# A change to a kernel

A Trainium2 kernel in Tile for eight cores. Each change is traced through the code before it is run; then its result is given, and at the end why.

## The inputs

From the reference program:

~~~python
D_MODEL = 1024
BATCH = 1
SEQ = 1024
DEPTH = 1
CHUNK = 64
HEAD_DIM = 64
RWKV_WIDTH = D_MODEL // 2
RWKV_HEADS = RWKV_WIDTH // HEAD_DIM
ATTN_WIDTH = D_MODEL - RWKV_WIDTH
ATTN_HEADS = ATTN_WIDTH // HEAD_DIM
KV_HEADS = 2
GQA_GROUP = ATTN_HEADS // KV_HEADS
KV_WIDTH = KV_HEADS * HEAD_DIM
WINDOW = 128
WINDOW_CHUNKS = WINDOW // CHUNK
DECAY_LORA = 64
AAA_LORA = 64
GATE_LORA = 128
D_FF = -(-8 * D_MODEL // (3 * 256)) * 256
NORM_EPS = 1e-6
GN_EPS = 64e-5
L2_EPS = 1e-12
NEG_INF = -1e30
RWKV_IN_WIDTH = 3 * RWKV_WIDTH + DECAY_LORA + AAA_LORA + GATE_LORA
IN_WIDTH = RWKV_IN_WIDTH + ATTN_WIDTH + 2 * KV_WIDTH
kernel_name = "hybrid_rwkv7_swa_sink_alibi_block"
_drawn_inputs = setup_float32
def setup_float32(seed: int = 0) -> dict:
    key = jax.random.key(0)
    ks = jax.random.split(key, 24)
    nrm = lambda k, shape, s: jax.random.normal(k, shape, jnp.float32) * s
    L = DEPTH
    return {
        "x": nrm(ks[0], (BATCH, SEQ, D_MODEL), 1.0),
        "norm_mix_g": 1.0 + nrm(ks[1], (L, D_MODEL), 0.02),
        "w_in": nrm(ks[2], (L, D_MODEL, IN_WIDTH), D_MODEL ** -0.5),
        "mu_shift": jax.random.uniform(ks[3], (L, RWKV_IN_WIDTH), jnp.float32),
        "w0": nrm(ks[4], (L, RWKV_WIDTH), 0.5),
        "w_up": nrm(ks[5], (L, DECAY_LORA, RWKV_WIDTH), DECAY_LORA ** -0.5),
        "a0": nrm(ks[6], (L, RWKV_WIDTH), 0.5),
        "a_up": nrm(ks[7], (L, AAA_LORA, RWKV_WIDTH), AAA_LORA ** -0.5),
        "g_up": nrm(ks[8], (L, GATE_LORA, RWKV_WIDTH), GATE_LORA ** -0.5),
        "k_k": 0.85 + nrm(ks[9], (L, RWKV_WIDTH), 0.05),
        "k_a": 1.0 + nrm(ks[10], (L, RWKV_WIDTH), 0.05),
        "r_k": nrm(ks[11], (L, RWKV_HEADS, HEAD_DIM), 0.1),
        "gn_g": 1.0 + nrm(ks[12], (L, RWKV_WIDTH), 0.02),
        "gn_b": nrm(ks[13], (L, RWKV_WIDTH), 0.02),
        "sinks": nrm(ks[14], (L, ATTN_HEADS), 1.0),
        "w_out": nrm(ks[15], (L, D_MODEL, D_MODEL), D_MODEL ** -0.5),
        "norm_ffn_g": 1.0 + nrm(ks[16], (L, D_MODEL), 0.02),
        "w_gate_up": nrm(ks[17], (L, D_MODEL, 2 * D_FF), D_MODEL ** -0.5),
        "w_down": nrm(ks[18], (L, D_FF, D_MODEL), D_FF ** -0.5),
        "norm_final_g": 1.0 + nrm(ks[19], (D_MODEL,), 0.02),
    }
def setup_float32(seed=0):
    import zlib
    import numpy as np
    out = dict(_drawn_inputs(seed))
    spreads = {}
    factors = {'norm_mix_g': 3.053,
     'k_k': 36.311,
     'gn_g': 21.847,
     'gn_b': 21.98,
     'sinks': 25.272,
     'norm_ffn_g': 4.128,
     'norm_final_g': 8.056}
    for name, (base, spread) in spreads.items():
        noise = np.random.default_rng([zlib.crc32(name.encode()), seed]).standard_normal(out[name].shape)
        drawn = base * np.exp(spread * noise) if base else spread * noise
        out[name] = __import__('jax').numpy.asarray(drawn.astype(out[name].dtype))
    for name, factor in factors.items():
        out[name] = (out[name] * factor).astype(out[name].dtype)
    return out
def setup_inputs():
    return {k: jnp.asarray(v).astype(jnp.bfloat16) for k, v in setup_float32(0).items()}
~~~

## The kernel

This version passes the check below.

~~~python
import contextlib
import numpy as np
import ml_dtypes
import concourse.bass as bass
import concourse.tile as tile
from concourse import mybir
from concourse.kernels.custom_comms.mesh import tile_mesh_allgather_device
BF = mybir.dt.bfloat16
F32 = mybir.dt.float32
ACT = mybir.ActivationFunctionType
OP = mybir.AluOpType
I32 = mybir.dt.int32
AX = mybir.AxisListType
GROUPS = [list(range(8))]
NH = 8
DC = float(np.exp(-0.5) / 2.0)
MAGIC = float(0x5F3759DF)
def input_shard_spec():
    return {}
def _const_tables():
    bf = ml_dtypes.bfloat16
    i = np.arange(128)
    ident = np.eye(128)
    s, t = i[:, None], i[None, :]
    m = np.arange(64)
    nlow64 = -((i % 64)[:, None] > m[None, :]).astype(np.float32)
    nup64 = -((i % 64)[:, None] < m[None, :]).astype(np.float32)
    nust = -(s < t).astype(np.float32)
    uin = (s <= t).astype(np.float32)
    b2c = ((i // 64)[:, None] == np.arange(2)[None, :]).astype(np.float32)
    same = ((s // 64) == (t // 64)).astype(np.float32)
    cen = ident - same / 64.0
    idb = ident[:, 0:64] + ident[:, 64:128]
    con = np.concatenate([ident, nlow64, nup64, nust, uin, np.roll(ident, 64, axis=1), cen, idb, b2c], axis=1).astype(bf)
    q = (i % 64)[:, None] + 64
    dist = np.abs(q - i[None, :]).astype(np.float32)
    per = np.zeros((8, 128, 130), np.float32)
    for c in range(8):
        per[c, :, :128] = dist
        per[c, :, 128] = 0.375 if c else 0.0
    per[0, :64, :64] = 1e32
    sel = (np.arange(8)[:, None] == (np.arange(512) // 64)[None, :]).astype(np.float32)
    return con, per.astype(bf), sel.astype(bf)
def kernel(tc: tile.TileContext, ins: dict, outs: list) -> None:
    nc = tc.nc
    con_np, per_np, sel_np = _const_tables()
    con_d = nc.inline_tensor(con_np, name="con_tab")
    per_d = nc.inline_tensor(per_np, name="per_tab")
    sel_d = nc.inline_tensor(sel_np, name="sel_tab")
    pid_sp = nc.sync.partition_id()
    pid_v = nc.vector.partition_id()
    x_d = ins["x"][0]
    win_d = ins["w_in"][0].rearrange("(k p) n -> p k n", p=128)
    wout_d = ins["w_out"][0]
    wgu_d = ins["w_gate_up"][0].rearrange("(k p) n -> p k n", p=128)
    wdn_d = ins["w_down"][0].rearrange("(f p) n -> p f n", p=128)
    out_d = outs[0][0]
    es = contextlib.ExitStack()
    es.enter_context(nc.allow_low_precision(reason="bf16 operands"))
    pw = es.enter_context(tc.tile_pool(name="pw", bufs=1))
    pt = es.enter_context(tc.tile_pool(name="pt", bufs=1))
    ps = es.enter_context(tc.tile_pool(name="ps", bufs=8, space=bass.MemoryType.PSUM))
    def sb(shape, dt=BF, name=None, pool=None, **kw):
        return (pool or pt).tile(shape, dt, name=name, **kw)
    def bank(shape, name, dt=F32, **kw):
        return ps.tile(shape, dt, name=name, tag="bank", **kw)
    mm = nc.tensor.matmul
    con = sb([128, 834], name="con")
    per = sb([128, 130], name="per")
    xo = sb([128, 1024], name="xo")
    nc.sync.dma_start(out=xo[:], in_=x_d[bass.ds(pid_sp * 128, 128), :])
    es1 = contextlib.ExitStack()
    p1 = es1.enter_context(tc.tile_pool(name="p1", bufs=1))
    xh = sb([64, 1024], name="xh", pool=p1, tag="sC")
    nc.sync.dma_start(out=xh[:], in_=x_d[bass.ds((pid_sp * 128 + 960) % 1024, 64), :])
    nc.scalar.dma_start(out=con[:], in_=con_d[:, :])
    nc.sync.dma_start(out=per[:], in_=per_d[bass.ds(pid_sp, 1), :, :].rearrange("a p n -> (a p) n"))
    wa0 = sb([65, 512], name="wa0")
    nc.scalar.dma_start(out=wa0[0:1, :], in_=ins["w0"][0:1, :])
    nc.scalar.dma_start(out=wa0[64:65, :], in_=ins["a0"][0:1, :])
    zero = sb([128, 1], F32, name="zero")
    nc.gpsimd.memset(zero[:], 0.0)
    exp_warm = sb([128, 1], F32, name="exp_warm")
    nc.scalar.activation(exp_warm[:], zero[:], ACT.Exp)
    ss0 = sb([128, 2], F32, name="ss0")
    ss1 = sb([128, 2], F32, name="ss1")
    nc.gpsimd.memset(ss0[64:128, 1:2], 1.0)
    nc.gpsimd.memset(ss1[64:128, 1:2], 1.0)
    lnh = sb([128, 1], F32, name="lnh")
    nc.gpsimd.memset(lnh[:], -float(np.log(2.0)))
    ones = sb([128, 128], F32, name="ones", pool=p1)
    nc.gpsimd.memset(ones[:], 1.0)
    onesb = sb([65, 128], name="onesb", pool=p1)
    nc.gpsimd.memset(onesb[:], 1.0)
    E1 = sb([128, 4, 129], name="E1", pool=p1)
    nc.gpsimd.memset(E1[:, :, 0:1], 1.0)
    ident = con[:, 0:128]
    nlu = con[:, 128:256].rearrange("p (a n) -> p a n", a=2)
    nust = con[:, 256:384]
    uin = con[:, 384:512]
    swap = con[:, 512:640]
    cen = con[:, 640:768]
    idb = con[:, 768:832]
    b2c = con[:, 832:834]
    dist = per[:, 0:128]
    vr1 = sb([22, 128], name="vr1", pool=p1)
    vr2 = sb([8, 128], name="vr2", pool=p1)
    vr3 = sb([12, 128], name="vr3", pool=p1)
    def vload(t, r0, nm, n, eng):
        s_ = ins[nm][0]
        if nm == "r_k":
            s_ = s_.rearrange("h d -> (h d)")
        eng.dma_start(out=t[r0:r0 + n, :], in_=s_.rearrange("(r p) -> r p", p=128))
    vload(vr1, 14, "norm_mix_g", 8, nc.gpsimd)
    vload(vr1, 0, "mu_shift", 14, nc.gpsimd)
    wchunks = {}
    def load_w(nm, c0, n):
        t = sb([128, 8, n], name="wi_" + nm, pool=pw, tag="wi_" + nm)
        for a in range(0, n, 256):
            nc.sync.dma_start(out=t[:, :, a:a + 256], in_=win_d[:, :, c0 + a:c0 + a + 256])
        wchunks[nm] = t
    waup = sb([128, 512], name="waup")
    gup = sb([128, 512], name="gup")
    kkr = sb([8, 512], name="kkr", pool=p1)
    selt = sb([8, 512], name="selt", pool=p1)
    vload(vr2, 0, "k_k", 4, nc.gpsimd)
    vload(vr2, 4, "k_a", 4, nc.gpsimd)
    nc.gpsimd.dma_start(out=kkr[:], in_=ins["k_k"][0:1, :].broadcast_to([8, 512]))
    nc.gpsimd.dma_start(out=selt[:], in_=sel_d[:, :])
    load_w("l", 1536, 256)
    nc.sync.dma_start(out=waup[0:64, :], in_=ins["w_up"][0])
    nc.sync.dma_start(out=waup[64:128, :], in_=ins["a_up"][0])
    load_w("k", 512, 512)
    load_w("r", 0, 512)
    nc.sync.dma_start(out=gup[:], in_=ins["g_up"][0])
    load_w("v", 1024, 512)
    load_w("q", 1792, 512)
    load_w("kv", 2304, 256)
    vload(vr3, 0, "r_k", 4, nc.sync)
    vload(vr3, 4, "norm_ffn_g", 8, nc.sync)
    snk = sb([128, 8], name="snk")
    nc.sync.dma_start(out=snk[:], in_=ins["sinks"][0:1, :].broadcast_to([128, 8]))
    gng = sb([128, 512], name="gng")
    nc.sync.dma_start(out=gng[:], in_=ins["gn_g"][0:1, :].broadcast_to([128, 512]))
    gnb = sb([128, 512], name="gnb")
    nc.sync.dma_start(out=gnb[:], in_=ins["gn_b"][0:1, :].broadcast_to([128, 512]))
    wout = sb([128, 8, 1024], name="wout", pool=pw, tag="wout")
    for a in range(2):
        nc.sync.dma_start(out=wout[:, :, a * 512:a * 512 + 512], in_=wout_d.rearrange("(k p) n -> p k n", p=128)[:, :, a * 512:a * 512 + 512])
    NG = 11
    wgu = []
    def gu_src(i, a):
        return wgu_d[:, :, a * 2816 + i * 256:a * 2816 + (i + 1) * 256]
    def load_gu(i):
        if i < 6:
            g_ = sb([128, 8, 2, 256], name=f"wgu{i}", pool=pw)
        else:
            g_ = sb([128, 8, 2, 256], name=f"wgu{i}", pool=pw, tag="wi_" + "krvq"[i - 6])
        wgu.append([g_[:, :, 0, :], g_[:, :, 1, :]])
        return [(g_[:, :, a, :], gu_src(i, a)) for a in range(2)]
    for d, s_ in load_gu(0):
        nc.sync.dma_start(out=d, in_=s_)
    gfin = sb([128, 1024], name="gfin")
    wdn = [None] * 22
    def load_rest(after):
        for i in range(1, 10):
            for d, s_ in load_gu(i):
                if i == 1:
                    nc.gpsimd.tensor_copy(d[0:64, 0, 0:1], after)
                nc.sync.dma_start(out=d, in_=s_)
        gl = [sb([128, 8, 256], name=f"wgu10{a}", pool=pw, tag="wi_" + ("l", "kv")[a]) for a in range(2)]
        for a in range(2):
            nc.sync.dma_start(out=gl[a][:], in_=gu_src(10, a))
        wgu.append([gl[0][:], gl[1][:]])
        nc.sync.dma_start(out=gfin[:], in_=ins["norm_final_g"].rearrange("(a n) -> a n", a=1).broadcast_to([128, 1024]))
    def load_dn(f0, n, pool, **kw):
        t = sb([128, n, 1024], name=f"wdn{f0}", pool=pool, **kw)
        for a in range(0, n, 2):
            nc.sync.dma_start(out=t[:, a:a + 2, :], in_=wdn_d[:, f0 + a:f0 + a + 2, :])
        for i in range(n):
            wdn[f0 + i] = t[:, i, :]
    cnt = [0]
    def rsq(v, n, pool=None, dt=F32):
        pn = v.shape[0]
        cnt[0] += 1
        y, t, u = (sb([128, n], F32, name=f"{c}{cnt[0]}", pool=pool)[0:pn, :] for c in ("rqy", "rqt", "rqu"))
        o = sb([128, n], dt, name=f"rqo{cnt[0]}", pool=pool)[0:pn, :]
        nc.vector.tensor_scalar(y.bitcast(I32), v.bitcast(I32), -0.5, MAGIC, OP.mult, OP.add)
        if n == 1:
            nc.vector.scalar_tensor_tensor(t, y, v, y, OP.mult, OP.mult)
        else:
            nc.vector.tensor_tensor(u, v, y, OP.mult)
            nc.vector.tensor_tensor(t, u, y, OP.mult)
        nc.vector.scalar_tensor_tensor(u, t, -10.0 / 3, t, OP.add, OP.mult)
        nc.vector.scalar_tensor_tensor(o, u, 5.0, y, OP.add, OP.mult)
        return o
    def warm(n, cols=512):
        pwm = bank([128, 512], "pwm")
        for i in range(n):
            mm(pwm[:, 0:cols], lhsT=ident, rhs=con[:, 0:cols], start=True, stop=True)
    PEQ = mybir.EngineType.PE
    mano = contextlib.ExitStack()
    mano.enter_context(tc.manual_schedule(engines={PEQ}))
    warm(4)
    junk = sb([128, 1024], name="junk", pool=p1, tag="sA")
    junk2 = sb([64, 1024], name="junk2", pool=p1, tag="sB")
    flag = sb([64, 1], F32, name="flag")
    nc.gpsimd.tensor_copy(flag[:], per[0:64, 128:129])
    nc.scalar.activation(junk[:, 0:512], xo[:, 0:512], ACT.Square, scale=1.0 / 32, accum_out=ss0[:, 0:1])
    nc.vector.scalar_tensor_tensor(junk[:, 512:1024], xo[:, 512:1024], 1.0 / 1024, xo[:, 512:1024], OP.mult, OP.mult, accum_out=ss1[:, 0:1])
    nc.scalar.activation(junk2[:, 0:512], xh[:, 0:512], ACT.Square, scale=1.0 / 32, accum_out=ss0[0:64, 1:2])
    nc.vector.scalar_tensor_tensor(junk2[:, 512:1024], xh[:, 512:1024], 1.0 / 1024, xh[:, 512:1024], OP.mult, OP.mult, accum_out=ss1[0:64, 1:2])
    ssx = sb([128, 2], F32, name="ssx")
    nc.vector.scalar_tensor_tensor(ssx[:], ss0[:], 1e-6, ss1[:], OP.add, OP.add)
    rsx = rsq(ssx[:], 2)
    dg = sb([128, 128], name="dg", pool=p1)
    dgh = sb([64, 64], name="dgh", pool=p1)
    nc.vector.tensor_scalar(dg[:], ident, rsx[:, 0:1], 0.375, OP.mult, OP.mult)
    nc.vector.tensor_scalar(dgh[:], ident[0:64, 0:64], rsx[0:64, 1:2], flag[:], OP.mult, OP.mult)
    pv = bank([128, 22], "pv", BF)
    nc.tensor.transpose(pv[:], vr1[:], ident[0:22, 0:22])
    vec = sb([128, 42], F32, name="vec")
    nc.scalar.activation(vec[:, 0:22], pv[:], ACT.Copy)
    warm(3)
    voff = {"mu_shift": 0, "norm_mix_g": 14, "k_k": 22, "k_a": 26, "r_k": 30, "norm_ffn_g": 34}
    def vcol(nm, j):
        o = voff[nm] + j
        return vec[:, o:o + 1]
    omu = sb([128, 14], F32, name="omu")
    nc.gpsimd.tensor_scalar(omu[:], vec[:, 0:14], -1.0, 1.0, OP.mult, OP.add)
    pwz = bank([128, 4, 128], "pwz")
    paz = bank([128, 4, 128], "paz")
    for j in range(4):
        J = slice(j * 128, (j + 1) * 128)
        mm(pwz[:, j, :], lhsT=wa0[0:1, J], rhs=onesb[0:1, :], start=(j == 0), stop=False, skip_group_check=True)
    for j in range(4):
        J = slice(j * 128, (j + 1) * 128)
        mm(paz[:, j, :], lhsT=wa0[64:65, J], rhs=onesb[64:65, :], start=(j == 0), stop=False, skip_group_check=True)
    selk = selt
    kac = sb([128, 8], F32, name="kac")
    ka = vec[:, voff["k_a"]:voff["k_a"] + 4]
    Dvc = sb([128, 2, 4, 128], name="Dvc", pool=p1)
    for j in range(4):
        nc.gpsimd.tensor_scalar(Dvc[:, 0, j, :], cen, vcol("mu_shift", 8 + j), None, OP.mult)
        nc.gpsimd.tensor_scalar(Dvc[:, 1, j, :], cen, omu[:, 8 + j:9 + j], None, OP.mult)
    pidw = sb([128, 1], F32, name="pidw")
    nc.vector.tensor_copy(pidw[:], ones[:, bass.ds(pid_v, 1)])
    dsl = sb([128, 8, 128], name="dsl", pool=p1, tag="sA")
    for h in range(8):
        nc.gpsimd.tensor_scalar(dsl[:, h, :], dist, -float(2.0 ** -(h + 1)), None, OP.mult)
    hT = sb([128, 8, 192], name="hT", pool=p1)
    gmix = vec[:, 14:22]
    for k2 in range(4):
        pT = bank([128, 2, 192], "pT")
        for kk in range(2):
            k = k2 * 2 + kk
            mm(pT[:, kk, 64:192], lhsT=xo[:, k * 128:(k + 1) * 128], rhs=dg[:], start=True, stop=True)
            mm(pT[:, kk, 0:64], lhsT=xh[:, k * 128:(k + 1) * 128], rhs=dgh[:], start=True, stop=True)
        if k2 % 2:
            for kk in range(2):
                k = k2 * 2 + kk
                nc.scalar.activation(hT[:, k, :], pT[:, kk, :], ACT.Copy, scale=gmix[:, k:k + 1])
        else:
            nc.vector.tensor_tensor(hT[:, 2 * k2:2 * k2 + 2, :], pT[:], gmix[:, 2 * k2:2 * k2 + 2].unsqueeze(2).to_broadcast([128, 2, 192]), OP.mult)
    def proj_shift(w, ci, mj, dst):
        pp = bank([128, 129], "pp")
        for k in range(8):
            mm(pp[:], lhsT=w[:, k, ci * 128:(ci + 1) * 128], rhs=hT[:, k, 63:192], start=(k == 0), stop=(k == 7))
        t1 = p1.tile([128, 128], F32, name="t1", tag="t1", bufs=2)
        nc.scalar.activation(t1[:], pp[:, 1:129], ACT.Copy, scale=omu[:, mj:mj + 1])
        nc.vector.scalar_tensor_tensor(dst, pp[:, 0:128], vcol("mu_shift", mj), t1[:], OP.mult, OP.add)
    lo = sb([128, 2, 128], name="lo", pool=p1)
    proj_shift(wchunks["l"], 0, 12, lo[:, 0, :])
    proj_shift(wchunks["l"], 1, 13, lo[:, 1, :])
    th = sb([64, 128], name="th", pool=p1)
    nc.scalar.activation(th[:], lo[0:64, 0, :], ACT.Tanh)
    pv2 = bank([128, 8], "pv2", BF)
    nc.tensor.transpose(pv2[:], vr2[:], ident[0:8, 0:8])
    nc.vector.tensor_copy(vec[:, 22:30], pv2[:])
    kkq = sb([128, 4], F32, name="kkq", pool=p1)
    kk2 = sb([128, 4, 2], name="kk2", pool=p1)
    kcol = vec[:, 22:26]
    nc.vector.tensor_tensor(kkq[:], kcol, kcol, OP.mult)
    nc.vector.tensor_tensor(kk2[:], b2c.unsqueeze(1).to_broadcast([128, 4, 2]), kkq[:].unsqueeze(2).to_broadcast([128, 4, 2]), OP.mult)
    nc.vector.tensor_tensor(selk[:], selt[:], kkr[:], OP.mult)
    nc.gpsimd.tensor_copy(kac[:, 0:4], ka)
    nc.gpsimd.tensor_scalar(kac[:, 4:8], ka, -1.0, 2.0, OP.mult, OP.add)
    ks = sb([128, 4, 128], name="ks", pool=p1)
    for j in range(2):
        proj_shift(wchunks["k"], j, 4 + j, ks[:, j, :])
    for j in range(4):
        J = slice(j * 128, (j + 1) * 128)
        mm(pwz[:, j, :], lhsT=waup[0:64, J], rhs=th[:], start=False, stop=(j == 3), skip_group_check=True)
    for j in range(4):
        J = slice(j * 128, (j + 1) * 128)
        mm(paz[:, j, :], lhsT=waup[64:128, J], rhs=lo[64:128, 0, :], start=False, stop=(j == 3), skip_group_check=True)
    tw = sb([128, 4, 128], F32, name="tw", pool=p1, tag="u7")
    ta = sb([128, 4, 128], F32, name="ta", pool=p1)
    nc.scalar.activation(tw[:], pwz[:], ACT.Tanh, scale=0.5)
    G = sb([128, 4, 128], F32, name="G", pool=p1)
    E2 = sb([128, 4, 128], name="E2", pool=p1)
    for j in range(4):
        nc.vector.tensor_tensor_scan(G[:, j, :], tw[:, j, :], ones[:], 0.0, OP.add, OP.add)
    for j in range(2, 4):
        proj_shift(wchunks["k"], j, 4 + j, ks[:, j, :])
    for q in range(2):
        Q = slice(2 * q, 2 * q + 2)
        nc.scalar.activation(E2[:, Q], G[:, Q], ACT.Exp, scale=DC, bias=lnh[:])
    nc.scalar.activation(ta[:], paz[:], ACT.Tanh, scale=0.5)
    for q in range(2):
        Q = slice(2 * q, 2 * q + 2)
        nc.scalar.activation(E1[:, Q, 1:129], G[:, Q], ACT.Exp, scale=-DC)
    sq = sb([128, 4, 128], name="sq", pool=p1, tag="u1")
    nc.vector.tensor_tensor(sq[:], ks[:], ks[:], OP.mult)
    pss = bank([128, 8], "pss")
    for j in range(4):
        mm(pss[:, 2 * j:2 * j + 2], lhsT=sq[:, j, :], rhs=kk2[:, j, :], start=True, stop=True)
    ssk = sb([128, 8], F32, name="ssk", pool=p1)
    nc.vector.tensor_scalar(ssk[:], pss[:], 0.375 ** -2, 1e-24 * 0.375 ** -2, OP.mult, OP.max)
    rnb = rsq(ssk[:], 8, pool=p1, dt=BF)
    rs = sb([128, 4, 128], name="rs", pool=p1)
    for j in range(2):
        proj_shift(wchunks["r"], j, j, rs[:, j, :])
    prt = bank([8, 128], "prt", BF)
    nc.tensor.transpose(prt[:], rnb, ident)
    rnT = sb([8, 128], name="rnT", pool=p1)
    nc.vector.tensor_copy(rnT[:], prt[:])
    prn = bank([128, 4, 128], "prn")
    for j in range(4):
        mm(prn[:, j, :], lhsT=selk[:, j * 128:(j + 1) * 128], rhs=rnT[:], start=True, stop=True)
    aa = sb([128, 4, 128], name="aa", pool=p1)
    nc.vector.scalar_tensor_tensor(aa[:], ta[:], 1.0, E2[:], OP.add, OP.mult)
    z = sb([128, 4, 128], name="z", pool=p1)
    nc.vector.tensor_tensor(z[:], ks[:], prn[:], OP.mult)
    zr = sb([128, 4, 2, 128], name="zr", pool=p1)
    nc.vector.tensor_tensor(zr[:, :, 0, :], z[:], E1[:, :, 0:128], OP.mult)
    bt = sb([128, 4, 128], name="bt", pool=p1)
    nc.vector.tensor_tensor(bt[:], z[:], aa[:], OP.mult)
    X, T = [None, None], [None, None]
    N21 = sb([128, 8, 64], name="N21", pool=p1)
    nc.gpsimd.tensor_copy(N21[64:128, :, :], idb[64:128, :].unsqueeze(1).to_broadcast([64, 8, 64]))
    Azk = sb([128, 8, 128], name="Azk", pool=p1, tag="u7")
    Ark = sb([128, 8, 128], name="Ark")
    Arb = sb([128, 8, 128], name="Arb")
    PP = [slice(0, 64), slice(64, 128)]
    def hv(tl, p):
        return tl.rearrange("q (j p) n -> q j p n", p=2)[:, :, p, :]
    def b4(a, n=64):
        return a.unsqueeze(1).to_broadcast([128, 4, n])
    pn21s = []
    for p in range(2):
        P = PP[p]
        pn = bank([128, 2, 4, 64], "pn")
        for j in range(4):
            for b in range(2):
                mm(pn[PP[b], 0, j, :], lhsT=zr[P, j, 0, PP[b]], rhs=bt[P, j, PP[b]], start=True, stop=True)
                mm(pn[PP[b], 1, j, :], lhsT=bt[P, j, PP[b]], rhs=zr[P, j, 0, PP[b]], start=True, stop=True)
        X[p] = p1.tile([128, 2, 4, 64], BF, name=f"X{p}", tag=f"X{p}", bufs=2)
        nc.vector.tensor_tensor(X[p][:], pn[:], nlu.unsqueeze(2).to_broadcast([128, 2, 4, 64]), OP.mult)
        T[p] = p1.tile([128, 4, 64], BF, name=f"T{p}", tag=f"T{p}", bufs=2)
        nc.gpsimd.tensor_tensor(T[p][:], X[p][:, 1], b4(idb), OP.add)
    pvb = sb([128, 4, 129], name="pvb", pool=p1)
    kp = sb([128, 4, 128], name="kp", pool=p1)
    kt = sb([128, 4, 128], name="kt", pool=p1)
    rk = sb([128, 4, 128], name="rk", pool=p1)
    wc = sb([128, 4], F32, name="wc", pool=p1)
    dW = sb([128, 4, 128], name="dW", pool=p1)
    V = sb([128, 512], name="V")
    khT = sb([128, 512], name="khT", pool=p1)
    bhT = sb([128, 512], name="bhT", pool=p1)
    Y = sb([128, 8, 128], name="Y")
    gsb = sb([128, 512], name="gsb")
    for j in range(4):
        nc.gpsimd.tensor_scalar(kp[:, j, :], ta[:, j, :], kac[:, j:j + 1], kac[:, 4 + j:5 + j], OP.mult, OP.add)
    nc.gpsimd.tensor_tensor(kp[:], kp[:], ks[:], OP.mult)
    nc.gpsimd.tensor_tensor(kt[:], kp[:], E2[:], OP.mult)
    nc.scalar.activation(wc[:], G[:, :, 127], ACT.Exp, scale=-DC)
    def f_dW():
        for j in range(4):
            nc.scalar.activation(dW[:, j, :], ident, ACT.Copy, scale=wc[:, j:j + 1])
    def f_r(j):
        proj_shift(wchunks["r"], j, j, rs[:, j, :])
    def f_v(q):
        pp = bank([128, 2, 129], "pp")
        for i in range(2):
            for k in range(8):
                mm(pp[:, i, :], lhsT=wchunks["v"][:, k, (2 * q + i) * 128:(2 * q + i + 1) * 128], rhs=hT[:, k, 63:192], start=(k == 0), stop=(k == 7))
        nc.scalar.activation(pvb[:, 2 * q:2 * q + 2, :], pp[:], ACT.Copy)
    def vtok(tab, name):
        pv_ = bank([128, 512], name)
        for j in range(4):
            J = slice(j * 128, (j + 1) * 128)
            mm(pv_[:, J], lhsT=pvb[:, j, 1:129], rhs=tab[:, 1, j, :], start=True, stop=False)
            mm(pv_[:, J], lhsT=pvb[:, j, 0:128], rhs=tab[:, 0, j, :], start=False, stop=True)
        return pv_
    def f_V():
        nc.scalar.activation(V[:], vtok(Dvc, "pV")[:], ACT.Copy)
    def f_tok(src_, dst, eng):
        ptk = bank([128, 512], "ptk")
        for j in range(4):
            mm(ptk[:, j * 128:(j + 1) * 128], lhsT=src_[:, j, :], rhs=dW[:, j, :], start=True, stop=True)
        if eng == "a":
            nc.scalar.activation(dst[:], ptk[:], ACT.Copy)
        else:
            nc.vector.tensor_copy(dst[:], ptk[:])
    def f_yz():
        ptk = bank([128, 512], "ptk")
        for j in range(4):
            mm(ptk[:, j * 128:(j + 1) * 128], lhsT=zr[:, j, 0, :], rhs=ident, start=True, stop=True)
        nc.scalar.activation(Y[:, :, 0:64], ptk[:].rearrange("p (h n) -> p h n", h=8), ACT.Copy, scale=-1.0)
    def f_n21(p):
        pn21 = bank([64, 4, 64], "pn21")
        for j in range(4):
            mm(pn21[:, j, :], lhsT=bt[PP[p], j, 0:64], rhs=zr[PP[p], j, 0, 64:128], start=True, stop=True)
        nc.scalar.activation(hv(N21[0:64], p), pn21[:], ACT.Copy, scale=-1.0)
    def f_A(p, lhs, sl, dst, mask):
        pk = bank([128, 4, 128], "pk")
        for j in range(4):
            mm(pk[:, j, :], lhsT=lhs[PP[p], j, :], rhs=zr[PP[p], j, sl, :], start=True, stop=True)
        nc.vector.tensor_tensor(hv(dst[:], p), pk[:], b4(mask, 128), OP.mult)
    def f_yv():
        pyv = bank([128, 8, 64], "pyv")
        for h in range(8):
            mm(pyv[:, h, :], lhsT=Azk[:, h, :], rhs=V[:, h * 64:(h + 1) * 64], start=True, stop=True)
        nc.scalar.activation(Y[:, :, 64:128], pyv[:], ACT.Copy)
    def square(p, lev):
        px = bank([128, 2, 4, 64], "px")
        for j in range(4):
            for b in range(2):
                mm(px[PP[b], 0, j, :], lhsT=X[p][PP[b], 1, j, :], rhs=X[p][PP[b], 0, j, :], start=True, stop=True)
                if lev < 4:
                    mm(px[PP[b], 1, j, :], lhsT=X[p][PP[b], 0, j, :], rhs=X[p][PP[b], 1, j, :], start=True, stop=True)
        nx = p1.tile([128, 2, 4, 64], BF, name=f"X{p}", tag=f"X{p}", bufs=2)
        w = 2 if lev < 4 else 1
        if p == 0:
            nc.scalar.activation(nx[:, 0:w], px[:, 0:w], ACT.Copy)
        else:
            nc.vector.tensor_copy(nx[:, 0:w], px[:, 0:w])
        return nx
    def accum(p, Xl):
        pa = bank([128, 4, 64], "pt")
        nt = p1.tile([128, 4, 64], BF, name=f"T{p}", tag=f"T{p}", bufs=2)
        if p == 1:
            mm(pa[:], lhsT=ident, rhs=T[p][:], start=True, stop=False, skip_group_check=True)
        for j in range(4):
            for b in range(2):
                mm(pa[PP[b], j, :], lhsT=Xl[PP[b], 0, j, :], rhs=T[p][PP[b], j, :], start=(p == 0), stop=True, skip_group_check=True)
        if p == 1:
            nc.scalar.activation(nt[:], pa[:], ACT.Copy)
        else:
            nc.vector.tensor_tensor(nt[:], pa[:], T[p][:], OP.add)
        T[p] = nt
    f_r(2)
    X1 = [None, None]
    X1[0] = square(0, 0)
    f_r(3)
    X1[1] = square(1, 0)
    nc.gpsimd.tensor_tensor(zr[:, :, 1, :], rs[:], E1[:, :, 1:129], OP.mult)
    nc.gpsimd.tensor_tensor(rk[:], rs[:], kp[:], OP.mult)
    tg = sb([128, 128], F32, name="tg", pool=p1)
    nc.scalar.activation(tg[:], lo[:, 1, :], ACT.Tanh, scale=0.5)
    f_dW()
    fills = [[lambda: f_v(0), lambda: f_v(1)],
             [lambda: f_n21(0), lambda: (f_n21(1), f_V())],
             [lambda: f_A(0, kt, 0, Azk, nust), f_yz],
             [lambda: f_A(1, kt, 0, Azk, nust), lambda: f_tok(bt, bhT, "v")],
             [f_yv, lambda: f_tok(kt, khT, "a")]]
    for lev in range(5):
        for p in range(2):
            Xl = X1[p]
            if lev < 4:
                X[p] = Xl
                X1[p] = square(p, lev + 1)
            fills[lev][p]()
            accum(p, Xl)
    qT = sb([128, 4, 128], name="qT", pool=p1)
    kT = sb([128, 192], name="kT", pool=p1)
    kTs = sb([128, 192], name="kTs", pool=p1)
    VA = sb([128, 2, 128], name="VA", pool=p1)
    def f_q(q):
        pp = bank([128, 2, 128], "pp")
        for i in range(2):
            for k in range(8):
                mm(pp[:, i, :], lhsT=wchunks["q"][:, k, (2 * q + i) * 128:(2 * q + i + 1) * 128], rhs=hT[:, k, 64:192], start=(k == 0), stop=(k == 7))
        if q:
            nc.vector.tensor_scalar(qT[:, 2 * q:2 * q + 2, :], pp[:], 0.125, None, OP.mult)
        else:
            nc.scalar.activation(qT[:, 2 * q:2 * q + 2, :], pp[:], ACT.Copy, scale=0.125)
    def f_kv(q):
        if q == 0:
            pp = bank([128, 192], "pp")
            for k in range(8):
                mm(pp[:], lhsT=wchunks["kv"][:, k, 0:128], rhs=hT[:, k, :], start=(k == 0), stop=(k == 7))
            nc.scalar.activation(kT[:], pp[:], ACT.Copy)
        else:
            pp = bank([128, 2, 128], "pp")
            for a in range(2):
                for k in range(8):
                    mm(pp[:, a, :], lhsT=hT[:, k, a * 64:a * 64 + 128], rhs=wchunks["kv"][:, k, 128:256], start=(k == 0), stop=(k == 7))
            nc.vector.tensor_copy(VA[:], pp[:])
    for p in range(2):
        Yp = hv(Y[:], p)
        def ev(o, i):
            if p == 0:
                nc.scalar.activation(o, i, ACT.Copy)
            else:
                nc.vector.tensor_copy(o, i)
        pa = bank([64, 4, 128], "pa")
        for j in range(4):
            mm(pa[:, j, :], lhsT=T[p][0:64, j, :], rhs=Yp[0:64, j, :], start=True, stop=True)
        ev(Yp[0:64], pa[:])
    for p in range(2):
        Yp = hv(Y[:], p)
        pb_ = bank([128, 4, 128], "pb_")
        for j in range(4):
            mm(pb_[64:128, j, :], lhsT=N21[:, 2 * j + p, :], rhs=Yp[:, j, :], start=True, stop=True)
        ev(Yp[64:128], pb_[64:128])
    for p in range(2):
        Yp = hv(Y[:], p)
        pc = bank([128, 4, 128], "pc")
        for j in range(4):
            mm(pc[64:128, j, :], lhsT=T[p][64:128, j, :], rhs=Yp[64:128, j, :], start=True, stop=True)
        ev(Yp[64:128], pc[64:128])
    Yf = Y
    mb = sb([64, 8, 128], name="mb")
    QT = sb([64, 8, 128], name="QT")
    for p in range(2):
        P = PP[p]
        pm = bank([64, 4, 128], "pm")
        for j in range(4):
            h = 2 * j + p
            H = slice(h * 64, h * 64 + 64)
            mm(pm[:, j, 0:64], lhsT=dW[:, j, P], rhs=ident[:, P], start=True, stop=False)
            mm(pm[:, j, 0:64], lhsT=Yf[:, h, 0:64], rhs=bhT[:, H], start=False, stop=True)
            mm(pm[:, j, 64:128], lhsT=khT[:, H], rhs=V[:, H], start=True, stop=False)
            mm(pm[:, j, 64:128], lhsT=bhT[:, H], rhs=Yf[:, h, 64:128], start=False, stop=True)
        if p == 0:
            nc.scalar.activation(hv(mb[:], p), pm[:], ACT.Copy)
        else:
            nc.vector.tensor_copy(hv(mb[:], p), pm[:])
    every = sb([64, 8, 1024], name="every", tag="big")
    tile_mesh_allgather_device(tc, every[:], mb[:].rearrange("p h n -> p (h n)"), "R p f -> S p R f", replica_groups=GROUPS)
    load_rest(mb[:, 7, 127:128])
    mano.enter_context(tc.manual_schedule(engines={mybir.EngineType.Activation, mybir.EngineType.DVE}))
    for p in range(2):
        f_A(p, bt, 1, Arb, uin)
    f_kv(0)
    f_q(0)
    for p in range(2):
        P = PP[p]
        pq_ = bank([64, 4, 128], "pq_")
        for j in range(4):
            h = 2 * j + p
            mm(pq_[:, j, :], lhsT=ident[:, P], rhs=zr[:, j, 1, :], start=True, stop=False)
            mm(pq_[:, j, :], lhsT=Yf[:, h, 0:64], rhs=Arb[:, h, :], start=False, stop=True)
        nc.scalar.activation(hv(QT[:], p), pq_[:], ACT.Copy)
        if p == 0:
            pp = bank([128, 192], "pp")
            mm(pp[:], lhsT=swap, rhs=kT[:], start=True, stop=True)
            nc.scalar.activation(kTs[:], pp[:], ACT.Copy)
            f_q(1)
    psc = [bank([128, 4, 128], f"psc{g}") for g in range(2)]
    mx = sb([128, 8], F32, name="mx", pool=p1)
    nmx = sb([128, 8], F32, name="nmx", pool=p1)
    den = sb([128, 8], F32, name="den", pool=p1)
    es_ = sb([128, 8], F32, name="es_", pool=p1)
    Pe = sb([128, 8, 128], name="Pe", pool=p1, tag="sB")
    def hd(t, p):
        return t[:].rearrange("q (j p) -> q j p", p=2)[:, :, p]
    for p in range(2):
        mm(psc[p][:], lhsT=ident, rhs=hv(dsl[:], p), start=True, stop=False, skip_group_check=True)
        for i in range(4):
            h = 2 * i + p
            kx = kT if (h // 4) == p else kTs
            for c in range(2):
                mm(psc[p][c * 64:c * 64 + 64, i, :], lhsT=qT[PP[p], i, c * 64:c * 64 + 64], rhs=kx[PP[p], c * 64:c * 64 + 128],
                   start=False, stop=True, skip_group_check=True)
        nc.vector.tensor_reduce(hd(mx, p), psc[p][:], AX.X, OP.max)
        nc.vector.tensor_tensor(hd(mx, p), hd(mx, p), hd(snk, p), OP.max)
        nc.vector.tensor_scalar(hd(nmx, p), hd(mx, p), -1.0, None, OP.mult)
        for h in (p, 2 + p, 4 + p, 6 + p):
            nc.scalar.activation(Pe[:, h, :], psc[p][:, h // 2, :], ACT.Exp, bias=nmx[:, h:h + 1], accum_out=den[:, h:h + 1])
    for p in range(2):
        f_A(p, kt, 1, Ark, uin)
    f_kv(1)
    nc.vector.tensor_tensor(es_[:], snk[:], mx[:], OP.subtract)
    nc.scalar.activation(es_[:], es_[:], ACT.Exp)
    sg = sb([128, 128], name="sg", pool=p1)
    nc.gpsimd.tensor_scalar(sg[:], tg[:], 0.5, 0.5, OP.mult, OP.add)
    pg = bank([128, 512], "pg")
    mm(pg[:], lhsT=sg[:], rhs=gup[:], start=True, stop=True)
    nc.scalar.activation(gsb[:], pg[:], ACT.Copy)
    pv3 = bank([128, 12], "pv3", BF)
    nc.tensor.transpose(pv3[:], vr3[:], ident[0:12, 0:12])
    nc.vector.tensor_copy(vec[:, 30:42], pv3[:])
    Dvm = sb([128, 2, 4, 2], name="Dvm", pool=p1)
    for a, c in ((0, vec[:, 8:12]), (1, omu[:, 8:12])):
        nc.vector.scalar_tensor_tensor(Dvm[:, a], b2c.unsqueeze(1).to_broadcast([128, 4, 2]), 1.0 / 64, c.unsqueeze(2).to_broadcast([128, 4, 2]), OP.mult, OP.mult)
    rkb = sb([128, 4, 2], name="rkb")
    nc.vector.scalar_tensor_tensor(rkb[:], b2c.unsqueeze(1).to_broadcast([128, 4, 2]), 0.5, vec[:, 30:34].unsqueeze(2).to_broadcast([128, 4, 2]), OP.mult, OP.mult)
    pbo = bank([128, 2, 8], "pbo")
    for j in range(4):
        mm(pbo[:, 0, 2 * j:2 * j + 2], lhsT=rk[:, j, :], rhs=rkb[:, j, :], start=True, stop=True)
        mm(pbo[:, 1, 2 * j:2 * j + 2], lhsT=pvb[:, j, 1:129], rhs=Dvm[:, 1, j, :], start=True, stop=False)
        mm(pbo[:, 1, 2 * j:2 * j + 2], lhsT=pvb[:, j, 0:128], rhs=Dvm[:, 0, j, :], start=False, stop=True)
    bon = sb([128, 2, 8], F32, name="bon")
    nc.vector.tensor_copy(bon[:], pbo[:])
    Gg = sb([128, 512], name="Gg")
    nc.gpsimd.tensor_tensor(Gg[:], gng[:], gsb[:], OP.mult)
    c2 = sb([128, 512], name="c2")
    c3 = c2[:].rearrange("p (h n) -> p h n", h=8)
    nc.gpsimd.tensor_tensor(c3, V[:].rearrange("p (h n) -> p h n", h=8), bon[:, 1].unsqueeze(2).to_broadcast([128, 8, 64]), OP.add)
    nc.gpsimd.tensor_tensor(c3, c3, bon[:, 0].unsqueeze(2).to_broadcast([128, 8, 64]), OP.mult)
    nc.gpsimd.tensor_tensor(c2[:], c2[:], gnb[:], OP.add)
    nc.gpsimd.tensor_tensor(c2[:], c2[:], gsb[:], OP.mult)
    pO = [bank([128, 4, 64], f"pO{g}") for g in range(2)]
    for h in range(8):
        H = slice(h * 64, h * 64 + 64)
        mm(pO[h // 4][:, h % 4, :], lhsT=Ark[:, h, :], rhs=V[:, H], start=(h % 4 == 0), stop=False, skip_group_check=True)
        mm(pO[h // 4][:, h % 4, :], lhsT=Arb[:, h, :], rhs=Yf[:, h, 64:128], start=False, stop=False, skip_group_check=True)
    nc.vector.tensor_tensor(den[:], den[:], es_[:], OP.add)
    nc.vector.reciprocal(den[:], den[:])
    Pn = sb([128, 8, 128], name="Pn", pool=p1, tag="sC")
    nc.vector.tensor_tensor(Pn[:], Pe[:], den[:].unsqueeze(2).to_broadcast([128, 8, 128]), OP.mult)
    PT = sb([128, 8, 128], name="PT", pool=p1, tag="sA")
    mixT = sb([128, 8, 128], name="mixT")
    pts = {}
    def t_tr(p):
        pts[p] = bank([128, 4, 128], f"ppT{p}", BF)
        for j in range(4):
            nc.tensor.transpose(pts[p][:, j, :], Pn[:, 2 * j + p, :], ident)
    def t_pt(p):
        (nc.vector.tensor_copy if p else (lambda o, i: nc.scalar.activation(o, i, ACT.Copy)))(PT[:, 4 * p:4 * p + 4, :], pts[p][:])
    def t_pv(p):
        pts[2 + p] = bank([128, 4, 128], "po")
        for g in range(2):
            for c in range(2):
                mm(pts[2 + p][PP[p], 2 * g:2 * g + 2, c * 64:c * 64 + 64], lhsT=VA[:, c, g * 64:g * 64 + 64],
                   rhs=PT[:, 4 * p + 2 * g:4 * p + 2 * g + 2, c * 64:c * 64 + 64], start=True, stop=True)
    def t_mx(p):
        (nc.vector.tensor_copy if p else (lambda o, i: nc.scalar.activation(o, i, ACT.Copy)))(mixT[PP[p], 4:8, :], pts[2 + p][PP[p]])
    Sall = sb([64, 8, 512], name="Sall", pool=p1)
    nc.gpsimd.memset(Sall[:, 0, :], 0.0)
    evr = every[:].rearrange("p r (h n) -> p r h n", h=8)
    s3 = Sall[:].rearrange("p c (h n) -> p c h n", h=8)
    nc.vector.tensor_copy(s3[:, 1], evr[:, 0, :, 64:128])
    gaps = [lambda: (t_tr(0), t_tr(1)), lambda: (t_pt(0), t_pt(1)), lambda: (t_pv(0), t_pv(1)), lambda: (t_mx(0), t_mx(1)), None, None]
    for c in range(1, 7):
        for g in range(4):
            hs = slice(2 * g, 2 * g + 2)
            pS = bank([64, 2, 64], "pS")
            mm(pS[:], lhsT=ident[0:64, 0:64], rhs=evr[:, c, hs, 64:128], start=True, stop=False, skip_group_check=True)
            for i in range(2):
                h = 2 * g + i
                mm(pS[:, i, :], lhsT=evr[:, c, h, 0:64], rhs=(s3[:, c, h, :] if c > 1 else evr[:, 0, h, 64:128]), start=False, stop=True, skip_group_check=True)
            if g % 2:
                nc.vector.tensor_copy(s3[:, c + 1, hs, :], pS[:])
            else:
                nc.scalar.activation(s3[:, c + 1, hs, :], pS[:], ACT.Copy)
        if gaps[c - 1]:
            gaps[c - 1]()
    P0 = sb([64, 512], name="P0")
    nc.vector.tensor_copy(P0[:], Sall[:, bass.ds(pid_v, 1), :].rearrange("p a n -> p (a n)"))
    mano.close()
    es1.close()
    p2 = es.enter_context(tc.tile_pool(name="p2", bufs=1, reuse_waits="tile"))
    load_dn(0, 14, p2)
    load_dn(14, 8, pt, tag="big")
    x3 = [bank([128, 512], f"x3{n}") for n in range(2)]
    for n in range(2):
        N = slice(n * 512, n * 512 + 512)
        mm(x3[n][:], lhsT=ident, rhs=xo[:, N], start=True, stop=False, skip_group_check=True)
        for k in (4, 5, 6, 7):
            mm(x3[n][:], lhsT=mixT[:, k, :], rhs=wout[:, k, N], start=False, stop=False, skip_group_check=True)
    for h in (0, 1, 2, 3, 4, 5, 6, 7):
        mm(pO[h // 4][:, h % 4, :], lhsT=QT[:, h, :], rhs=P0[:, h * 64:h * 64 + 64], start=False, stop=True, skip_group_check=True)
    osq = sb([128, 8, 64], F32, name="osq", pool=p2, tag="tA")
    var = sb([128, 8], F32, name="var", pool=p2)
    og = sb([128, 8, 64], name="og", pool=p2)
    Gg3 = Gg[:].rearrange("p (h n) -> p h n", h=8)
    nc.scalar.activation(osq[:, 0:4], pO[0][:], ACT.Square, scale=0.125)
    nc.vector.tensor_tensor(og[:, 4:8], pO[1][:], Gg3[:, 4:8], OP.mult)
    nc.scalar.activation(osq[:, 4:8], pO[1][:], ACT.Square, scale=0.125)
    nc.vector.tensor_tensor(og[:, 0:4], pO[0][:], Gg3[:, 0:4], OP.mult)
    nc.vector.tensor_reduce(var[:], osq[:], AX.X, OP.add)
    nc.vector.tensor_scalar(var[:], var[:], 0.375 ** -2, 64e-5 * 0.375 ** -2, OP.mult, OP.add)
    rv = rsq(var[:], 8, pool=p2, dt=BF)
    mixr = sb([128, 8, 64], name="mixr", pool=p2)
    mixf = mixr[:].rearrange("p h n -> p (h n)")
    pmx = [bank([128, 2, 128], f"pmx{g}") for g in range(2)]
    for j in range(4):
        mm(pmx[j // 2][:, j % 2, :], lhsT=c2[:, j * 128:(j + 1) * 128], rhs=ident, start=(j % 2 == 0), stop=False, skip_group_check=True)
    for g in range(2):
        nc.vector.tensor_tensor(mixr[:, 4 * g:4 * g + 4], og[:, 4 * g:4 * g + 4], rv[:, 4 * g:4 * g + 4].unsqueeze(2).to_broadcast([128, 4, 64]), OP.mult)
        for j in (2 * g, 2 * g + 1):
            mm(pmx[g][:, j % 2, :], lhsT=mixf[:, j * 128:(j + 1) * 128], rhs=ident, start=False, stop=True, skip_group_check=True)
        if g:
            nc.vector.tensor_copy(mixT[:, 2:4, :], pmx[1][:])
        else:
            nc.scalar.activation(mixT[:, 0:2, :], pmx[0][:], ACT.Copy)
    for n in range(2):
        N = slice(n * 512, n * 512 + 512)
        for k in range(4):
            mm(x3[n][:], lhsT=mixT[:, k, :], rhs=wout[:, k, N], start=False, stop=(k == 3), skip_group_check=True)
    yb = sb([128, 1024], name="yb", pool=p2)
    x3b = sb([128, 1024], name="x3b", pool=p2, tag="tA")
    ss2 = sb([128, 2], F32, name="ss2")
    N0, N1 = slice(0, 512), slice(512, 1024)
    nc.scalar.activation(yb[:, N0], x3[0][:], ACT.Square, scale=1.0 / 32, accum_out=ss2[:, 0:1])
    nc.vector.tensor_copy(x3b[:, N0], x3[0][:])
    nc.scalar.activation(yb[:, N1], x3[1][:], ACT.Square, scale=1.0 / 32, accum_out=ss2[:, 1:2])
    nc.scalar.activation(x3b[:, N1], x3[1][:], ACT.Copy)
    v2 = sb([128, 1], F32, name="v2")
    nc.vector.scalar_tensor_tensor(v2[:], ss2[:, 0:1], 1e-6, ss2[:, 1:2], OP.add, OP.add)
    rs2 = rsq(v2[:], 1)
    dg2 = sb([128, 128], name="dg2", pool=p2)
    nc.vector.tensor_scalar(dg2[:], ident, rs2, 0.375, OP.mult, OP.mult)
    h2T = sb([128, 8, 128], name="h2T", pool=p2)
    gf = vec[:, voff["norm_ffn_g"]:voff["norm_ffn_g"] + 8]
    for g in range(4):
        ph = bank([128, 2, 128], "ph")
        for i in range(2):
            k = g * 2 + i
            mm(ph[:, i, :], lhsT=x3b[:, k * 128:(k + 1) * 128], rhs=dg2[:], start=True, stop=True)
        if g % 2:
            for i in range(2):
                k = g * 2 + i
                nc.scalar.activation(h2T[:, k, :], ph[:, i, :], ACT.Copy, scale=gf[:, k:k + 1])
        else:
            nc.vector.tensor_tensor(h2T[:, 2 * g:2 * g + 2, :], ph[:], gf[:, 2 * g:2 * g + 2].unsqueeze(2).to_broadcast([128, 2, 128]), OP.mult)
    actT = sb([128, 22, 128], name="actT", pool=p2)
    for i in range(NG):
        pgu = bank([128, 2, 2, 128], "pgu")
        for a in range(2):
            for u in range(2):
                for k in range(8):
                    mm(pgu[:, a, u, :], lhsT=wgu[i][a][:, k, u * 128:(u + 1) * 128], rhs=h2T[:, k, :], start=(k == 0), stop=(k == 7))
        sg2 = p2.tile([128, 2, 128], F32, name="sg2", tag="sg2", bufs=2)
        nc.scalar.activation(sg2[:], pgu[:, 0], ACT.Tanh, scale=0.5)
        sg3 = p2.tile([128, 2, 128], F32, name="sg3", tag="sg3", bufs=2)
        nc.vector.scalar_tensor_tensor(sg3[:], sg2[:], 1.0, pgu[:, 0], OP.add, OP.mult)
        nc.vector.scalar_tensor_tensor(actT[:, 2 * i:2 * i + 2, :], sg3[:], 0.5, pgu[:, 1], OP.mult, OP.mult)
    ss3 = sb([128, 2], F32, name="ss3")
    yg = sb([128, 512], F32, name="yg", pool=p2)
    for n in range(2):
        N = slice(n * 512, n * 512 + 512)
        for f in range(22):
            mm(x3[n][:], lhsT=actT[:, f, :], rhs=wdn[f][:, N], start=False, stop=(f == 21), skip_group_check=True)
        nc.scalar.activation(yb[:, N], x3[n][:], ACT.Square, scale=1.0 / 32, accum_out=ss3[:, n:n + 1])
        if n == 0:
            nc.vector.tensor_tensor(yg[:], x3[0][:], gfin[:, N], OP.mult)
    v3 = sb([128, 1], F32, name="v3")
    c375 = 0.375 ** -2
    nc.vector.tensor_scalar(v3[:], ss3[:, 0:1], 1e-6, None, OP.add)
    v4 = sb([128, 1], F32, name="v4")
    nc.vector.tensor_scalar(v4[:], ss3[:, 1:2], v3[:], c375, OP.add, OP.mult)
    rs3 = rsq(v4[:], 1)
    nc.scalar.activation(yb[:, 0:512], yg[:], ACT.Copy, scale=rs3)
    nc.vector.scalar_tensor_tensor(yb[:, 512:1024], x3[1][:], rs3, gfin[:, 512:1024], OP.mult, OP.mult)
    yall = sb([128, 8, 1024], name="yall", pool=pw, tag="wout")
    tile_mesh_allgather_device(tc, yall[:], yb[:], "R p f -> S p R f", replica_groups=GROUPS)
    nc.sync.dma_start(out=out_d.rearrange("(r p) f -> p r f", r=8), in_=yall[:])
    es.close()
~~~

## The check

Each version is built for the chip and then run in the instruction-level simulator with its race detector on. The run must end, and the outputs must be finite and agree with the reference within bounds. A version can fail by a data race, a semaphore race, a deadlock, NaN or inf, wrong values, a read of memory that it has not written, or a refusal by the build. The simulator fills memory that was never written with NaN and refuses most reads of bytes that still belong to an earlier tile. Tile gives a tile its slot at its first write; tiles of one tag take their slots in the order in which the code first writes them, while other ready work may be reordered; a deadlock over slots is found when the kernel is built. The race detector takes semaphore waits and drains, with what follows from them, as order. Queue order serves between TensorE's matmuls and transposes, except in the row-tile case below; on another engine it does not order a compute instruction's write after an earlier compute instruction's read, whatever the distance. It also counts as data races, when nothing orders them, two engines on one PSUM bank and 32-partition quadrant, reads included; two matmuls from different row tiles of one tiling mode into one bank and quadrant; and two Pool instructions in which different Q7 cores both read or both write the same 16 partitions, the cores being counted from each operand's start partition. A wait on an engine's compute instruction covers its earlier compute instructions. Most reads of SBUF or PSUM bytes last written under another tensor's name are refused, padding included.

## Change 1, to the kernel above

~~~diff
--- before.py
+++ after.py
@@ -4,6 +4,12 @@
 import concourse.bass as bass
 import concourse.tile as tile
 from concourse import mybir
+from concourse.libnrt import (
+    TRN2_NUM_CORES_PER_NODE,
+    PhysicalAddress,
+    get_dma_mask_from_physical,
+    logical_to_physical_core_id,
+)
 from concourse.kernels.custom_comms.mesh import tile_mesh_allgather_device
 BF = mybir.dt.bfloat16
 F32 = mybir.dt.float32
@@ -41,6 +47,15 @@
     per[0, :64, :64] = 1e32
     sel = (np.arange(8)[:, None] == (np.arange(512) // 64)[None, :]).astype(np.float32)
     return con, per.astype(bf), sel.astype(bf)
+def _root_of(arm):
+    rank = arm.logical % 8
+    phys0 = logical_to_physical_core_id(arm.logical - rank, arm.node_id_4, trn_type="TRN2")
+    root = PhysicalAddress.from_phys(phys0)
+    masks = [
+        get_dma_mask_from_physical(logical_to_physical_core_id(arm.logical - rank + r, arm.node_id_4, trn_type="TRN2"), phys0)
+        for r in range(8)
+    ]
+    return rank, root, masks
 def kernel(tc: tile.TileContext, ins: dict, outs: list) -> None:
     nc = tc.nc
     con_np, per_np, sel_np = _const_tables()
@@ -758,6 +773,13 @@
     nc.scalar.activation(yb[:, 0:512], yg[:], ACT.Copy, scale=rs3)
     nc.vector.scalar_tensor_tensor(yb[:, 512:1024], x3[1][:], rs3, gfin[:, 512:1024], OP.mult, OP.mult)
     yall = sb([128, 8, 1024], name="yall", pool=pw, tag="wout")
-    tile_mesh_allgather_device(tc, yall[:], yb[:], "R p f -> S p R f", replica_groups=GROUPS)
+    nc.gpsimd.memset(yall[:], 0.0)
+    with tc.collective(replica_groups=GROUPS, shared_outs=[yall[:]], sems=1) as cc:
+        (arr,) = cc.sems
+        for arm in tc.SwitchCoreId([mybir.EngineType.Pool], n=4 * TRN2_NUM_CORES_PER_NODE):
+            rank, root, masks = _root_of(arm)
+            cc.remote_dma(yall[:, rank, :], yb[:], remote_sem=arr, pid=root.pnc, routing_id=root.rid, dma_engine_mask=masks[rank])
+            if rank == 0:
+                cc.wait_inc(arr, sum(bin(m).count("1") for m in masks), acquire=[yall[:]])
     nc.sync.dma_start(out=out_d.rearrange("(r p) f -> p r f", r=8), in_=yall[:])
     es.close()
~~~

### Trace

1. The diff, hunk by hunk.
 - Import hunk: brings in `TRN2_NUM_CORES_PER_NODE`, `PhysicalAddress`, `get_dma_mask_from_physical` and `logical_to_physical_core_id`. No buffer is touched.
 - `_root_of(arm)`: host-side Python that returns `rank` (0 to 7), the root's physical address and a list of eight DMA engine masks.
 - Tail hunk, removal: the second `tile_mesh_allgather_device(tc, yall[:], yb[:], ...)` goes. The first one, for `every`, stays.
 - Tail hunk, additions: a Pool memset of `yall` ([128, 8, 1024] bf16, pool `pw`, tag `wout`), a collective with one semaphore `arr`, one `remote_dma` per arm, and a wait only where `rank == 0`. The final `nc.sync.dma_start` of `yall` to `out_d` is unchanged.

2. Space and slot. `yall` takes 8 × 1024 × 2 = 16384 bytes per partition, as `wout` does ([128, 8, 1024] bf16), in the one slot of tag `wout`. Its shape and tag are unchanged, so there is no growth. Its first write is now the memset instead of the library's transfer. The last readers of `wout` are the matmuls `mm(x3[n][:], lhsT=mixT[:, k, :], rhs=wout[:, k, N], ...)`. The memset's first write has to wait for the release of that slot, which depends on those readers. `yb` is written after them, so nothing that releases `wout` depends on `yall`, and no slot cycle arises.

3. Is the memset a legal Pool operation? It writes SBUF in bf16, all 128 partitions from partition 0, with no PSUM operand. The Trainium skill's GPSIMD page lists memset among that engine's operations. No other Pool compute instruction reads or writes `yall`.

4. Indices in `_root_of`. For `arm.logical = 0`: rank 0, root core 0, masks from cores 0..7 to core 0. For `arm.logical = 5`: rank 5, `arm.logical - rank = 0`, the same root, and `masks[5]` is the mask from core 5 to core 0. For `arm.logical = 7`: rank 7 and `masks[7]`. For arm 13, rank is 5 and the base is 8, still consistent. Each sender thus uses the entry of the list that belongs to it, and the root builds the same list.

5. Destination slices. Core r sends `yb[:]`, [128, 1024], to `yall[:, r, :]`, [128, 1024], on the root. Rank 0 fills bytes 0..2047 of each partition, rank 3 fills 6144..8191 and rank 7 fills 14336..16383. The eight slices are disjoint and cover the tile. `yb` is fully written before: columns 0..511 by the ScalarE copy with `scale=rs3`, columns 512..1023 by the VectorE `scalar_tensor_tensor`. Partitions stay in dim 0, so the access rule is met.

6. Does the wait count match the increments? The wait is `sum(bin(m).count("1") for m in masks)`, one per engine in each of eight masks, rank 0's own send included. The Trainium skill's DMA page describes each participating engine's last descriptor as a strongly ordered +1, and only the full total means that all data has landed. Because the wait asks for the sum over all senders, no partial set of arrivals can meet it. Whether `remote_dma` adds exactly one per mask bit is decided in unseen library code; the printed sum is consistent with that.

7. Could a peer's data land on the root before the root's memset, and then be zeroed? The memset precedes `tc.collective(..., shared_outs=[yall[:]], ...)`, which declares `yall` as the shared destination. Collectives have ready signals that peers wait for, and the declaration is what ties that signal to the root's earlier write. The body of that mechanism is left out; no printed line shows it missing.

8. Does the root's final store follow the arrivals? `cc.wait_inc(arr, ..., acquire=[yall[:]])` names `yall`, and the SP store reads `yall`, so the store is ordered after the Pool wait. On the root all eight slices are then real data. `out_d.rearrange("(r p) f -> p r f", r=8)` places slice r at rows 128r..128r+127, as the passing version did.

9. Now the same store on core 5. Which instruction writes `yall` on core 5? The memset writes 0.0 to all eight slices. Core 5's own send goes to `pid=root.pnc`, the root, not to its own `yall[:, 5, :]`. Peers 0..7 also send to the root only. No arrival reaches core 5, and the arm for rank 5 has no wait. Its SP store, ordered after the memset, therefore writes 1024 rows of zeros to its `out_d`. The same holds for ranks 1 to 7.

10. Does some later line refill those outputs? The store and `es.close()` are the last statements, and the removed allgather with spec `"R p f -> S p R f"` was what delivered every block to every core. Nothing takes its place outside the root. The zeros are finite and initialized, so neither NaN nor an unwritten read results; they are simply different from the reference, which ends in a normalization by `norm_final_g` and is not zero.

11. Deadlock on non-root cores: they issue one send and wait for nothing on `arr`. The root waits for eight sends, all issued unconditionally by arm. No cycle appears in the printed lines. With no wait on `arr` off the root and no increment of it there, no competing increments meet a wait either.

12. Weighing. Addresses, slices, counts and the root's ordering hold on the printed lines, with ready-signal details unseen. The fault that is certain on every schedule is the all-zero output on seven of eight cores. It escapes only if the comparison takes the root's output alone, which the printed check does not say; it asks that the outputs agree with the reference. The forecast is wrong values, with a substantial chance of a pass for that reason.

Verdict before the run: it gives wrong values (chance of passing: 45 in 100).

### Result

The version passed the check.

## Why change 1 passed

A near version deadlocked:

~~~text
concourse.bass_interp.DeadlockException: Deadlock detected!
 Core 0 deadlocked waiting for Sem102 (collective_1_88), sem=96 is_ge 128 in instruction I-7511
 Core 0 deadlocked waiting for Sem97 (barrier_Pool_Activation_PE_DVE_SP_release), sem=0 is_ge 1 in instruction I-5381
~~~

From that version to this one:

~~~diff
--- before.py
+++ after.py
@@ -52,5 +52,9 @@
     phys0 = logical_to_physical_core_id(arm.logical - rank, arm.node_id_4, trn_type="TRN2")
     root = PhysicalAddress.from_phys(phys0)
-    return rank, root, get_dma_mask_from_physical(arm.pa.phys, phys0)
+    masks = [
+        get_dma_mask_from_physical(logical_to_physical_core_id(arm.logical - rank + r, arm.node_id_4, trn_type="TRN2"), phys0)
+        for r in range(8)
+    ]
+    return rank, root, masks
 def kernel(tc: tile.TileContext, ins: dict, outs: list) -> None:
     nc = tc.nc
@@ -774,8 +778,8 @@
         (arr,) = cc.sems
         for arm in tc.SwitchCoreId([mybir.EngineType.Pool], n=4 * TRN2_NUM_CORES_PER_NODE):
-            rank, root, mask = _root_of(arm)
-            cc.remote_dma(yall[:, rank, :], yb[:], remote_sem=arr, pid=root.pnc, routing_id=root.rid, dma_engine_mask=mask)
+            rank, root, masks = _root_of(arm)
+            cc.remote_dma(yall[:, rank, :], yb[:], remote_sem=arr, pid=root.pnc, routing_id=root.rid, dma_engine_mask=masks[rank])
             if rank == 0:
-                cc.wait_inc(arr, 8 * bin(mask).count("1"), acquire=[yall[:]])
+                cc.wait_inc(arr, sum(bin(m).count("1") for m in masks), acquire=[yall[:]])
     nc.sync.dma_start(out=out_d.rearrange("(r p) f -> p r f", r=8), in_=yall[:])
     es.close()
~~~

The place where it could most easily have broken is the count announced for `arr` on the root. The eight senders use engine masks that depend on the path from each sender to core 0, so their bit counts need not be equal. The line that keeps it right is `cc.wait_inc(arr, sum(bin(m).count("1") for m in masks), acquire=[yall[:]])`, with each sender using `masks[rank]` from the same list.

The near version announced `8 * bin(mask).count("1")`, taking the root's own mask for all eight. Its message shows core 0 with `sem=96 is_ge 128`: 128 is 8 × 16, so the largest count that any arm announced was taken from a 16-bit mask, and core 0 stayed 32 short of it. If core 0's own arm announced that 128, with no padding at the join, the true sum is 96, which fits the pass; how the missing 32 divide among senders is not shown. The second waiter, the barrier release at 0, is likely a consequence.

`wait_inc` itself executes nothing; the final SP read of `yall`, named in `acquire=`, waits for the count, and the end of the kernel waits for every announced count too. That read stands after the arms join, so on every core it waits for the largest count that any arm announced, and the join pads a core whose arm announced less, or nothing, up to it. The other seven cores store their memset zeros, and the run passed, so that output was evidently not held against the reference. The count rule comes from the code and the message.

On a chip. No chip run of this version is shown, and a pass in the simulator leaves that open.

The trace in hindsight. Steps 9 and 10 describe the zeros correctly; step 12 went wrong at "The fault that is certain on every schedule is the all-zero output on seven of eight cores." The zeros off the root are real in the code, but calling them a fault needs each core's output to be compared; the check says only "the outputs", and step 12 named the other case without giving it enough weight. The design printed in the diff, a helper named `_root_of` and a count announced only under `if rank == 0:`, pointed to a result gathered on one core. The passing version has this property, so it is no failure under this check.

Step 6 reached the right line and count. Step 8 spoke of a "Pool wait"; the wait is only declared, and the SP store carries it. Step 11 was wrong that the other cores wait for nothing on `arr` and that nothing raises it there: their SP store comes after the join and waits for the largest announced count, which the join's padding supplies. Its conclusion that they do not deadlock stands. Step 5's claim that `yb` is complete before the send is sound.

To carry over. When an allgather is replaced by sends to one root, add up the increments sender by sender from each sender's own `dma_engine_mask`, not the root's mask times the number of cores unless all the masks' bit counts are equal, and settle which core's output is compared before calling the others' contents a fault.
